# A change to a kernel

A Trainium2 kernel in raw Bass. Each change is traced through the code before it is run; then its result is given, and at the end why.

## The inputs

From the reference program:

~~~python
D_MODEL = 2048
BATCH = 1
SEQ = 256
DEPTH = 2
GRID_W = 64
CTX_LEN = 256
D_MIX = D_MODEL
SGU_WIDTH = D_MIX // 2
SGU_GROUPS = 8
SGU_GROUP_DIM = SGU_WIDTH // SGU_GROUPS
CHUNK = 128
ATTN_WIDTH = D_MIX - SGU_WIDTH
HEAD_DIM = 128
N_Q_HEADS = ATTN_WIDTH // HEAD_DIM
N_KV_HEADS = 2
KV_WIDTH = N_KV_HEADS * HEAD_DIM
Q_BLOCK = 128
ROPE_THETA = 10000.0
EPS = 1e-6
SPLIT_POINTS = (
    SGU_WIDTH,
    2 * SGU_WIDTH,
    3 * SGU_WIDTH,
    3 * SGU_WIDTH + ATTN_WIDTH,
    3 * SGU_WIDTH + ATTN_WIDTH + KV_WIDTH,
    3 * SGU_WIDTH + ATTN_WIDTH + 2 * KV_WIDTH,
)
KV_START = SPLIT_POINTS[3]
KV_END = SPLIT_POINTS[5]
D_IN = SPLIT_POINTS[5] + ATTN_WIDTH
DEPTH_2 = 4
N_MIXERS = 4
N_SSD = (DEPTH_2 + 3) // 4
N_FOX = (DEPTH_2 + 2) // 4
N_MLA = (DEPTH_2 + 1) // 4
N_S5 = DEPTH_2 // 4
ALPHA = (2.0 * DEPTH_2) ** 0.25
BETA = (8.0 * DEPTH_2) ** -0.25
LN_EPS = 1e-5
RMS_EPS = 1e-6
SSD_EXPAND = 2
SSD_D_INNER = SSD_EXPAND * D_MODEL
SSD_HEADDIM = 64
SSD_GROUPS = 8
def setup_inputs(seed=0):
    out = dict(first_inputs(seed))
    for name, value in second_inputs(seed + 1).items():
        if name != "x":
            out[name + "_2"] = value
    return out
def setup_inputs(seed=0):
    import zlib
    import numpy as np
    out = dict(_drawn_inputs(seed))
    spreads = {}
    factors = {'ctx': 5.32,
     'norm_w': 8.0,
     'b_mod': 6.511,
     'b_sgu': 8.0,
     'v_norm_w': 8.0,
     'q_norm_w': 8.0,
     'k_norm_w': 8.0,
     'ssd_conv_b_2': 200.0,
     'ssd_d_2': 200.0,
     'ssd_norm_w_2': 64.0,
     'mla_q_norm_2': 8.0,
     'mla_kv_norm_2': 8.0,
     's5_lambda_re_2': 64.0,
     's5_lambda_im_2': 64.0,
     's5_log_step_2': 64.0,
     's5_b_re_2': 64.0,
     's5_b_im_2': 64.0,
     's5_c_re_2': 64.0,
     's5_c_im_2': 64.0,
     's5_d_2': 8.0,
     's5_w_glu_2': 3.788,
     's5_b_glu_2': 64.0,
     'ssd_a_log_2': 2.813}
    for name, (base, spread) in spreads.items():
        noise = np.random.default_rng([zlib.crc32(name.encode()), seed]).standard_normal(out[name].shape)
        drawn = base * np.exp(spread * noise) if base else spread * noise
        out[name] = jnp.asarray(drawn.astype(out[name].dtype))
    for name, factor in factors.items():
        out[name] = (out[name] * factor).astype(out[name].dtype)
    return out
~~~

## The kernel

This version passes the check below. Parts that the changes do not touch are left out, as marked.

~~~python
import math
from contextlib import ExitStack
from dataclasses import dataclass, field
from typing import Any, Callable
import numpy as np
import concourse.bass as bass
from concourse import mybir
F32 = mybir.dt.float32
F32R = mybir.dt.float32r
I32 = mybir.dt.int32
ACT = mybir.ActivationFunctionType
ALU = mybir.AluOpType
# ... lines 13 to 16 left out
T = 256
TT = 2 * T
# ... lines 19 to 22 left out
N_Q, N_KV = 8, 2
# ... lines 24 to 55 left out
    at, out = 0, {}
# ... lines 57 to 63 left out
    def __init__(self, sem, count=0):
        self.sem, self.count = sem, count
# ... lines 66 to 71 left out
        self.sem, self.base = sem, base
    def at(self, n):
        return self.base + n
class Order:
    def __init__(self, eng, sem):
        self.eng, self.sem, self.n = eng, sem, 0
# ... lines 78 to 96 left out
    at, out = 0, {}
# ... lines 98 to 111 left out
LAYER_ORDER = [(name, i) for name in "kv" for i in range(N_KV)] \
    + [(name, h) for h in range(N_Q) for name in ("q", "zb")] \
    + [(name, i) for i in range(SGU_GROUPS) for name in ("vg", "u")] + [("za", i) for i in range(SGU_GROUPS)]
LAYER_PLACE = dict(vg=("gate_in", 0), u=("gate_in", 8), za=("gate_in", 16), q=("attn_in", 0), k=("attn_in", 8),
                   v=("attn_in", 10), zb=("attn_in", 12))
# ... lines 117 to 170 left out
def mla_units(first):
    out = []
    for name, h in MLA_ORDER:
# ... lines 174 to 176 left out
        elif block % 2 == 0:
# ... lines 178 to 231 left out
class Block:
    kt: int
    width: int
# ... lines 235 to 260 left out
def build(nc, ins, out):
    with ExitStack() as ctx:
# ... lines 263 to 290 left out
        psum_all = ctx.enter_context(nc.psum_tensor("psum_all", [P, 8 * 512], F32))
        psum = [psum_all[:, i * 512:(i + 1) * 512] for i in range(8)]
# ... lines 293 to 375 left out
        def flow(blocks, banks=4, late=0, tensor_side=None, scalar_early=None, vector_side=None,
# ... lines 377 to 380 left out
            for g, item in enumerate(blocks):
# ... lines 382 to 386 left out
                elif item:
# ... lines 388 to 396 left out
            for j, block in enumerate(b for b in blocks if isinstance(b, Block)):
                place = j % banks if block.place is None else block.place
                block.bank, block.both = psum[place][:, 0:block.width], psum[place].rearrange("p (v t) -> p v t", v=2)
# ... lines 400 to 410 left out
            def multiply(pe, block, tiles, g):
# ... lines 412 to 419 left out
                for kk in tiles:
# ... lines 421 to 426 left out
                    if block.wide:
                        pe.matmul(block.both, w_hi[:, n % RING, cols], block.rhs(kk, BOTH, block.width),
                                  start=(kk == 0), stop=False)
                    else:
                        pe.matmul(sums, w_hi[:, n % RING, cols], block.rhs(kk, HIGH, block.width),
                                  start=(kk == 0), stop=False)
                        pe.matmul(sums, w_hi[:, n % RING, cols], block.rhs(kk, LOW, block.width),
                                  start=False, stop=False)
                    last = pe.matmul(sums, w_lo[:, n % RING, cols], block.rhs(kk, HIGH, block.width),
# ... lines 436 to 440 left out
            def tensor(pe):
# ... lines 442 to 445 left out
                elif before:
                    before.begin_tensor(pe)
                for g, item in list(enumerate(blocks))[opened:]:
                    if isinstance(item, Part):
                        piece(g)
                    elif item:
# ... lines 452 to 465 left out
            def scalar(act):
                if opened:
                    before.open_scalar(act, lambda n: split_hi(act, n0 + n))
                elif before:
# ... lines 470 to 484 left out
            def vector(dve):
                if opened:
                    before.open_vector(dve, lambda n: split_lo(dve, n0 + n))
                elif before:
# ... lines 489 to 753 left out
        def tile_of(a, first, k, width, offset):
            at = (first + k) * width + offset
# ... lines 756 to 1072 left out
                dve.reduce_sum(self.cols[:, 0:4], self.sums, AX_X).then_inc(self.spread.sem, 1)
                dve.wait_ge(self.rooted.sem, self.rooted.at(1))
                dve.reciprocal(self.cols[:, 8:12], self.cols[:, 4:8]).then_inc(self.inverted.sem, 1)
                dve.wait_ge(self.turned.sem, self.turned.at(1))
                n = len(self.pairs)
                for i in range(n + 2):
                    if i < n:
                        self.scale(dve, i)
                    if 0 < i <= n:
                        dve.wait_ge(self.scaled.sem, self.scaled.at(i))
                        self.whole_vector(dve, i - 1)
                    if i >= 2:
                        self.make_low(dve, i - 2)
                        split((i - 2) // 2)
            def wait_tile(self, pe, k):
                pe.wait_ge(self.low.sem, self.low.at(k // 2 * 2 + 2))
        class Tokens(Hand):
            def __init__(self):
                self.high, self.low = signal("tiles_high", KT), signal("tiles_low", KT)
            def split_high(self, act, b):
                act.wait_ge(taken["dve"], self.counts[b])
                act.activation(tile_of(act_hi, 0, b, T, 0), xT[:, b, :], ACT.Copy).then_inc(self.high.sem, 1)
            def split_low(self, dve, b):
                dve.wait_ge(self.high.sem, self.high.at(b + 1))
                dve.tensor_tensor(tile_of(act_lo, 0, b, T, 0), xT[:, b, :], tile_of(act_hi, 0, b, T, 0).bitcast(F32),
                                  ALU.subtract).then_inc(self.low.sem, 1)
            def wait_tile(self, pe, k):
                pe.wait_ge(self.low.sem, self.low.at(k + 1))
            def scalar(self, act, r):
                if 1 <= r < KT:
                    self.split_high(act, r - 1)
            def vector(self, dve, r):
                if 1 <= r < KT:
                    self.split_low(dve, r - 1)
            def begin_scalar(self, act, split):
                self.split_high(act, KT - 1)
            def begin_vector(self, dve, split):
                self.split_low(dve, KT - 1)
        class LayerSlots:
            def __init__(self, lead, lag, turn):
                at = self.at = {block: g + lead for g, block in enumerate(LAYER_ORDER)}
                n = self.n_in = len(LAYER_ORDER) + lead
                def by_slot(first, behind):
                    return {at[first, i] + behind: i for i in range(16) if (first, i) in at}
                self.k_stats, self.k_root, self.k_norm = by_slot("k", 1), by_slot("k", 2), by_slot("k", 2)
                self.k_spin, self.k_rope = by_slot("k", turn), by_slot("k", turn + 1)
                self.v_turn, self.v_copy = by_slot("v", 1), by_slot("v", 2)
                self.q_stats, self.q_rope = by_slot("q", 1), by_slot("q", 2)
                self.score, self.maximum = by_slot("q", 2), by_slot("q", 3)
                self.exp = self.normalise = by_slot("q", 3 + lag)
                self.p_turn, self.p_copy = by_slot("q", 3 + 2 * lag), by_slot("q", 4 + 2 * lag)
                self.mix, self.gate = by_slot("q", 4 + 2 * lag), by_slot("q", 5 + 2 * lag)
                self.head_split = by_slot("q", 6 + 2 * lag)
                self.s_turn, self.s_stats = by_slot("vg", 1), by_slot("vg", 2)
                self.s_copy, self.s_mix, self.s_add = by_slot("vg", 3), by_slot("vg", 3), by_slot("vg", 4)
                self.s_gate, self.s_split = by_slot("za", 1), {min(at["za", i] + 2, n): [] for i in range(8)}
                for i in range(8):
                    self.s_split[min(at["za", i] + 2, n)].append(i)
        def layer_flow(layer, before, behind):
            last = layer == DEPTH - 1
            width = T if last else TT
            chunks, parts = width // P, width // T
            lag = 1 if last else 0
            lead = LEAD["gate_in1"] if last else 3 * QUARTERED
            at_slot = LayerSlots(lead, lag, 2 if last else 3)
            at, n_in = at_slot.at, at_slot.n_in
            u, zb = at_work(f"u{layer}", [P, 8, width], 16), at_work(f"zb{layer}", [P, 8, width], 32)
            q = at_work(f"q{layer}", [P, 2, width], 48)
            k = at_work(f"k{layer}", [P, N_KV, TT], 52)
            v_raw, v_t = at_work(f"v{layer}", [P, TT], 56), at_work(f"v_t{layer}", [P, N_KV, TT], 58)
            probs = [at_work(f"probs{layer}_{i}", [P, 2, TT // (i + 1)], 62 + 4 * i) for i in range(parts)]
            probs_t = [at_work(f"probs_t{layer}_{i}", [P, 4 // (i + 1), T], 68 + 4 * i) for i in range(parts)]
            sq, root = at_work(f"qk_sq{layer}", [P, TT], 74), at_work(f"k_root{layer}", [P, TT], 76)
            spin = at_work(f"qk_spin{layer}", [P, T], 78)
            stat = [at_work(f"head_stat{layer}_{s}", [P, 32], 79 + 0.125 * s) for s in range(2)]
            s_stat = at_work(f"sgu_stat{layer}", [P, 16], 79.5)
            w_sgu = at_work(f"w_sgu{layer}", [P, SGU_GROUPS, CHUNK], 48)
            b_sgu = at_work(f"b_sgu{layer}", [P, SGU_GROUPS, CHUNK], 52)
            vg, vg_t = at_work(f"vg{layer}", [P, width], 56), at_work(f"vg_t{layer}", [P, width], 74)
            s_mixed = at_work(f"s_mixed{layer}", [P, width], 76)
# ... lines 1153 to 1162 stand in the diff
                signal(("head_" if n in ("v_turned", "v_copied") else "layer_") + n, N_KV) for n in names)
            names = ("q_stats", "q_rooted", "q_roped", "scored", "maxima", "exps", "normed", "p_turned", "p_copied",
                     "mixed", "gated", "y_high", "y_low")
            (q_stats, q_rooted, q_roped, scored, maxima, exps, normed, p_turned, p_copied, mixed, gated, head_high,
             head_low) = (signal("head_" + n, H) for n in names)
            names = ("s_turned", "s_squared", "s_rooted", "s_copied", "s_mixed", "s_added", "s_gated", "s_high")
            s_turned, s_squared, s_rooted, s_copied, s_mixed_done, s_added, s_gated, s_high = (
                signal("layer_" + n, G) for n in names)
            s_low = signal("layer_s_low", G)
            sgu_landed = [signal(f"sgu_landed{i}", 16) for i in range(2)]
            def tokens(c):
                return slice(c * P, c * P + P)
            def k_sum(pe, j):
                pe.wait_ge(taken["act"], blocks[at["k", j]].count)
                if j:
                    pe.wait_ge(k_rooted.sem, k_rooted.at(j))
                pe.matmul(psum[4], const("over_128"), sq[:, :], start=True, stop=True).then_inc(k_stats.sem, 1)
            def k_turn(pe, j):
                pe.wait_ge(k_normed.sem, k_normed.at(j + 1))
                if j:
                    pe.wait_ge(k_roped.sem, k_roped.at(j))
                pe.matmul(psum[5][:, 0:T], const("rotate"), k[:, j, 0:T], start=True, stop=True).then_inc(k_spun.sem, 1)
            def turn_v(pe, j):
                pe.wait_ge(taken["act"], blocks[at["v", j]].count)
                if j:
                    pe.wait_ge(v_copied.sem, v_copied.at(j))
                for c in range(4):
                    one = pe.transpose(psum[2][:, tokens(c)], v_raw[:, tokens(c)], const("ident"))
                one.then_inc(v_turned.sem, 1)
            def q_sum_and_turn(pe, h):
                pe.wait_ge(taken["act"], blocks[at["q", h]].count)
                if h == 0:
# ... lines 1195 to 1202 stand in the diff
                                    start=True, stop=True)
                one.then_inc(q_stats.sem, 1)
            def score(pe, h):
                pe.wait_ge(q_roped.sem, q_roped.at(h + 1))
                if h:
                    pe.wait_ge(exps.sem, exps.at(h))
                    if not last:
                        pe.wait_ge(p_copied.sem, p_copied.at(h))
                kv = h // (N_Q // N_KV)
                for tile in range(2):
                    one = pe.matmul(psum[2 + tile], q[:, h % 2, tokens(tile)], k[:, kv, :], start=True, stop=True)
                for tile in range(2 if not last else 0):
                    one = pe.matmul(psum[4][:, tile * T:tile * T + T], q[:, h % 2, tokens(2 + tile)], k[:, kv, T:TT],
                                    start=True, stop=True)
                one.then_inc(scored.sem, 1)
            def turn_probs(pe, h):
                pe.wait_ge(normed.sem, normed.at(h + 1))
                if last and h:
                    pe.wait_ge(p_copied.sem, p_copied.at(h))
                for tile in range(2):
                    for c in range(4):
                        col = c * T + tile * P
                        one = pe.transpose(psum[p_bank[col // 512]][:, col % 512:col % 512 + P],
                                           probs[0][:, tile, tokens(c)], const("ident"))
                for tile in range(2 if not last else 0):
                    for c in range(2):
                        col = c * T + tile * P
                        one = pe.transpose(psum[4][:, col:col + P], probs[1][:, tile, tokens(c)], const("ident"))
                one.then_inc(p_turned.sem, 1)
# ... lines 1232 to 1246 stand in the diff
                pe.wait_ge(taken["act"], blocks[at["vg", g]].count)
                if g:
                    pe.wait_ge(s_copied.sem, s_copied.at(g))
                elif not last:
                    pe.wait_ge(p_copied.sem, p_copied.at(H))
                for c in range(chunks):
                    one = pe.transpose(psum[s_bank][:, tokens(c)], vg[:, tokens(c)], const("ident"))
                one.then_inc(s_turned.sem, 1)
            def s_multiply(pe, g):
                for landed in sgu_landed:
                    pe.wait_ge(landed.sem, landed.at(16))
                pe.wait_ge(s_copied.sem, s_copied.at(g + 1))
                if g:
                    pe.wait_ge(s_added.sem, s_added.at(g))
                else:
                    pe.wait_ge(*((exps.sem, exps.at(H)) if last else (p_copied.sem, p_copied.at(H))))
                for c in range(chunks):
                    one = pe.matmul(psum[3][:, tokens(c)], vg_t[:, tokens(c)], w_sgu[:, g, :], start=True, stop=True)
                one.then_inc(s_mixed_done.sem, 1)
            def tensor_side(pe, g):
                if g in at_slot.mix:
                    mix(pe, at_slot.mix[g])
                if g in at_slot.score:
                    score(pe, at_slot.score[g])
                if g in at_slot.p_turn:
                    turn_probs(pe, at_slot.p_turn[g])
                if g in at_slot.v_turn:
                    turn_v(pe, at_slot.v_turn[g])
                if g in at_slot.k_stats:
                    k_sum(pe, at_slot.k_stats[g])
                if g in at_slot.k_spin:
                    k_turn(pe, at_slot.k_spin[g])
                if g in at_slot.q_stats:
                    q_sum_and_turn(pe, at_slot.q_stats[g])
                if g in at_slot.s_mix:
                    s_multiply(pe, at_slot.s_mix[g])
                if g in at_slot.s_turn:
                    s_transpose(pe, at_slot.s_turn[g])
            def copy_probs(act, h):
                act.wait_ge(p_turned.sem, p_turned.at(h + 1))
                if h:
                    act.wait_ge(mixed.sem, mixed.at(h))
                flat = probs_t[0][:, :, :].rearrange("p c t -> p (c t)")
                for c in range(2):
                    one = act.activation(flat[:, c * 512:(c + 1) * 512], psum[p_bank[c]], ACT.Copy)
                if not last:
                    one = act.activation(probs_t[1][:, :, :].rearrange("p c t -> p (c t)"), psum[4], ACT.Copy)
                one.then_inc(p_copied.sem, 1)
            def exponential(act, h):
                s = stat[h % 2]
                act.wait_ge(maxima.sem, maxima.at(h + 1))
                if h:
                    act.wait_ge(p_turned.sem, p_turned.at(h))
                for tile in range(2):
                    one = act.activation(probs[0][:, tile, :], psum[2 + tile], ACT.Exp, bias=s[:, 8 + tile:9 + tile],
                                         scale=s[:, tile:tile + 1], accum_out=s[:, 12 + tile:13 + tile])
                for tile in range(2 if not last else 0):
                    one = act.activation(probs[1][:, tile, :], psum[4][:, tile * T:tile * T + T], ACT.Exp,
                                         bias=s[:, 10 + tile:11 + tile], scale=s[:, 2 + tile:3 + tile],
                                         accum_out=s[:, 14 + tile:15 + tile])
                one.then_inc(exps.sem, 1)
            def load_sgu(act):
                act.wait_ge(scored.sem, scored.at(H))
                act.dma_start(w_sgu[:, :, :], ins["w_sgu"][layer]).then_inc(sgu_landed[0].sem, 16)
                act.dma_start(b_sgu[:, :, :].rearrange("p g c -> p (g c)"),
                              ins["b_sgu"][layer, 0].partition_broadcast(P)).then_inc(sgu_landed[1].sem, 16)
            def scalar_early(act, g):
                if at_slot.maximum.get(g) == H - 1:
                    load_sgu(act)
                if g in at_slot.p_copy and (last or at_slot.p_copy[g] < H - 1):
                    copy_probs(act, at_slot.p_copy[g])
                if g in at_slot.k_root:
                    j = at_slot.k_root[g]
                    act.wait_ge(k_stats.sem, k_stats.at(j + 1))
                    if j:
                        act.wait_ge(k_normed.sem, k_normed.at(j))
                    act.activation(root[:, :], psum[4], ACT.Sqrt, bias=const("eps_rms")).then_inc(k_rooted.sem, 1)
                if g in at_slot.v_copy:
                    j = at_slot.v_copy[g]
                    act.wait_ge(v_turned.sem, v_turned.at(j + 1))
                    act.activation(v_t[:, j, :], psum[2], ACT.Copy).then_inc(v_copied.sem, 1)
                if g in at_slot.q_rope:
                    h = at_slot.q_rope[g]
                    act.wait_ge(q_stats.sem, q_stats.at(h + 1))
                    if h >= 2:
                        act.wait_ge(exps.sem, exps.at(h - 1))
                    act.activation(stat[h % 2][:, 16:16 + chunks], psum[5][:, T:T + chunks], ACT.Sqrt,
                                   bias=const("eps_rms"), scale=1.0 / P).then_inc(q_rooted.sem, 1)
                if g in at_slot.exp:
                    exponential(act, at_slot.exp[g])
                if g in at_slot.s_copy:
                    i = at_slot.s_copy[g]
                    act.wait_ge(s_rooted.sem, s_rooted.at(i + 1))
                    for c in range(chunks):
                        one = act.activation(vg_t[:, tokens(c)], psum[s_bank][:, tokens(c)], ACT.Copy,
                                             scale=s_stat[:, 8 + c:9 + c])
                    one.then_inc(s_copied.sem, 1)
                if g in at_slot.s_stats:
# ... lines 1345 to 1347 left out
                        act.wait_ge(s_mixed_done.sem, s_mixed_done.at(i))
                    for c in range(chunks):
                        one = act.activation(vg_t[:, tokens(c)], psum[s_bank][:, tokens(c)], ACT.Square,
                                             accum_out=s_stat[:, c:c + 1])
                    one.then_inc(order["scalar"].sem, 1)
                    act.wait_ge(order["scalar"].sem, order["scalar"].step())
                    act.activation(s_stat[:, 4:4 + chunks], s_stat[:, 0:chunks], ACT.Sqrt, bias=const("eps_rms"),
                                   scale=1.0 / P).then_inc(s_squared.sem, 1)
                if last and g in at_slot.head_split:
                    head_split_high(act, at_slot.head_split[g])
                if last and g < n_in:
                    for i in at_slot.s_split.get(g, ()):
                        s_split_high(act, i)
                if not last and g == n_in:
                    for h in range(FIRST_HEADS, H):
                        head_split_high(act, h)
                    for i in range(G):
                        s_split_high(act, i)
            def scalar_first(act, g):
                if not last and at_slot.p_copy.get(g) == H - 1:
                    copy_probs(act, H - 1)
                if last and g == n_in:
                    for i in at_slot.s_split[g]:
                        s_split_high(act, i)
                if not last and g == n_in:
                    for h in range(FIRST_HEADS):
                        head_split_high(act, h)
            def head_split_high(act, h):
                act.wait_ge(gated.sem, gated.at(h + 1))
                act.activation(y_hi[:, 8 + h, :], zb[:, h, :], ACT.Copy).then_inc(head_high.sem, 1)
            def s_split_high(act, i):
                act.wait_ge(s_gated.sem, s_gated.at(i + 1))
                act.activation(y_hi[:, i, :], u[:, i, :], ACT.Copy).then_inc(s_high.sem, 1)
            def k_scale(dve, j):
                dve.wait_ge(k_rooted.sem, k_rooted.at(j + 1))
                dve.reciprocal(root[:, :], root[:, :]).then_inc(order["vector"].sem, 1)
                dve.wait_ge(order["vector"].sem, order["vector"].step())
                dve.scalar_tensor_tensor(out=k[:, j, :], in0=k[:, j, :], scalar=param("k_norm_w", layer, layer + 1),
                                         in1=root[:, :], op0=ALU.mult, op1=ALU.mult).then_inc(k_normed.sem, 1)
            def turn_forth(dve, x):
                ordered = order["vector"]
                dve.tensor_tensor(spin[:, :], psum[5][:, 0:T], const("sin"), ALU.mult)
                dve.tensor_tensor(x, x, const("cos"), ALU.mult).then_inc(ordered.sem, 1)
                dve.wait_ge(ordered.sem, ordered.step())
                return dve.tensor_tensor(x, x, spin[:, :], ALU.add)
            def k_rope(dve, j):
                dve.wait_ge(k_spun.sem, k_spun.at(j + 1))
                turn_forth(dve, k[:, j, 0:T]).then_inc(k_roped.sem, 1)
                dve.wait_ge(k_roped.sem, k_roped.at(j + 1))
            def q_rope(dve, h):
                ordered = order["vector"]
                s = stat[h % 2]
                dve.wait_ge(q_rooted.sem, q_rooted.at(h + 1))
                dve.reciprocal(s[:, 20:20 + chunks], s[:, 16:16 + chunks]).then_inc(ordered.sem, 1)
                dve.wait_ge(ordered.sem, ordered.step())
                dve.tensor_scalar(s[:, 0:chunks], s[:, 20:20 + chunks], P ** -0.5, None, ALU.mult)
                turn_forth(dve, q[:, h % 2, 0:T]).then_inc(q_roped.sem, 1)
                dve.wait_ge(q_roped.sem, q_roped.at(h + 1))
            def maximum(dve, h):
                ordered = order["vector"]
                s = stat[h % 2]
                dve.wait_ge(scored.sem, scored.at(h + 1))
                for tile in range(2):
                    one = dve.reduce_max(s[:, 4 + tile:5 + tile], psum[2 + tile], AX_X)
                for tile in range(2 if not last else 0):
                    one = dve.reduce_max(s[:, 6 + tile:7 + tile], psum[4][:, tile * T:tile * T + T], AX_X)
                one.then_inc(ordered.sem, 1)
                dve.wait_ge(ordered.sem, ordered.step())
                dve.scalar_tensor_tensor(out=s[:, 8:8 + chunks], in0=s[:, 4:4 + chunks], scalar=-1.0,
                                         in1=s[:, 0:chunks], op0=ALU.mult, op1=ALU.mult).then_inc(maxima.sem, 1)
            def normalise(dve, h):
                ordered = order["vector"]
                s = stat[h % 2]
                dve.wait_ge(exps.sem, exps.at(h + 1))
                dve.reciprocal(s[:, 24:24 + chunks], s[:, 12:12 + chunks]).then_inc(ordered.sem, 1)
                dve.wait_ge(ordered.sem, ordered.step())
                for c in range(chunks):
                    p = probs[c // 2][:, c % 2, :]
                    one = dve.tensor_scalar(p, p, s[:, 24 + c:25 + c], None, ALU.mult)
                one.then_inc(normed.sem, 1)
# ... lines 1428 to 1434 stand in the diff
            def s_finish(dve, i):
                dve.wait_ge(s_mixed_done.sem, s_mixed_done.at(i + 1))
                dve.wait_ge(taken["act"], blocks[at["u", i]].count)
                if i == 0:
                    dve.wait_ge(k_normed.sem, k_normed.at(N_KV))
                mixed_v = s_mixed[:, :].rearrange("p (c t) -> p c t", t=CHUNK)
                bias = b_sgu[:, i, :].unsqueeze(1).broadcast_to([P, chunks, CHUNK])
                col = PARAM_AT["v_norm_w"][0] + layer * SGU_GROUPS + i
                if i:
                    dve.wait_ge(order["vector"].sem, order["vector"].n)
                dve.scalar_tensor_tensor(out=mixed_v, in0=psum[3][:, 0:width].rearrange("p (c t) -> p c t", t=CHUNK),
                                         scalar=params[:, col:col + 1], in1=bias, op0=ALU.mult, op1=ALU.add) \
                   .then_inc(s_added.sem, 1)
                dve.wait_ge(s_added.sem, s_added.at(i + 1))
                dve.tensor_tensor(u[:, i, :], u[:, i, :], s_mixed[:, :], ALU.mult).then_inc(order["vector"].sem, 1)
                order["vector"].step()
            def s_gate(dve, i):
                dve.wait_ge(taken["act"], blocks[at["za", i]].count)
                dve.wait_ge(order["vector"].sem, order["vector"].n)
                dve.tensor_tensor(u[:, i, :], u[:, i, :], za[i % 2][:, :], ALU.mult).then_inc(s_gated.sem, 1)
            def head_split_low(dve, h):
                dve.wait_ge(head_high.sem, head_high.at(h + 1))
                dve.tensor_tensor(y_lo[:, 8 + h, :], zb[:, h, :], y_hi[:, 8 + h, :].bitcast(F32), ALU.subtract) \
                   .then_inc(head_low.sem, 1)
            def s_split_low(dve, i):
                dve.wait_ge(s_high.sem, s_high.at(i + 1))
                dve.tensor_tensor(y_lo[:, i, :], u[:, i, :], y_hi[:, i, :].bitcast(F32), ALU.subtract) \
                   .then_inc(s_low.sem, 1)
            def vector_side(dve, g):
                if g in at_slot.gate:
                    gate(dve, at_slot.gate[g])
                if g in at_slot.k_rope:
                    k_rope(dve, at_slot.k_rope[g])
                if g in at_slot.k_norm:
                    k_scale(dve, at_slot.k_norm[g])
                if g in at_slot.q_rope:
                    q_rope(dve, at_slot.q_rope[g])
                if last and g in at_slot.normalise:
                    normalise(dve, at_slot.normalise[g])
                if g in at_slot.maximum:
                    maximum(dve, at_slot.maximum[g])
                if not last and g in at_slot.normalise:
                    normalise(dve, at_slot.normalise[g])
                if g in at_slot.s_stats:
                    s_scale(dve, at_slot.s_stats[g])
                if g in at_slot.s_add:
                    s_finish(dve, at_slot.s_add[g])
                if g in at_slot.s_gate and not (last and g == n_in):
                    s_gate(dve, at_slot.s_gate[g])
                if last and g in at_slot.head_split:
                    head_split_low(dve, at_slot.head_split[g])
                if last and g < n_in:
                    for i in at_slot.s_split.get(g, ()):
                        s_split_low(dve, i)
                if not last and g == n_in:
                    for h in range(FIRST_HEADS, H):
                        head_split_low(dve, h)
                    for i in range(G):
                        s_split_low(dve, i)
            def vector_first(dve, g):
                if last and g == n_in:
                    s_gate(dve, at_slot.s_gate[g])
                    for i in at_slot.s_split[g]:
                        s_split_low(dve, i)
                if not last and g == n_in:
                    for h in range(FIRST_HEADS):
                        head_split_low(dve, h)
            def take_k(j):
                def take(act, ps):
                    if j:
                        act.wait_ge(k_stats.sem, k_stats.at(j))
                    act.activation(sq[:, :], ps, ACT.Square)
                    return act.activation(k[:, j, :], ps, ACT.Copy)
                return take
            def take_v(j):
                def take(act, ps):
                    if j:
                        act.wait_ge(v_turned.sem, v_turned.at(j))
                    return act.activation(v_raw[:, :], ps, ACT.Copy)
                return take
            def take_q(h):
                def take(act, ps):
                    if h == 0:
                        act.wait_ge(k_stats.sem, k_stats.at(N_KV))
# ... lines 1519 to 1522 left out
                    act.activation(sq[:, 0:width], ps, ACT.Square)
                    return act.activation(q[:, h % 2, :], ps, ACT.Copy, scale=param("q_norm_w", layer, layer + 1))
                return take
            def take_vg(i):
                def take(act, ps):
                    act.wait_ge(*((s_turned.sem, s_turned.at(i)) if i else (v_turned.sem, v_turned.at(N_KV))))
# ... lines 1529 to 1538 left out
            def take_zb(h):
                return lambda act, ps: act.activation(zb[:, h, :], ps, ACT.Silu)
# ... lines 1541 to 1551 left out
            def both(kk, part, w):
                if not last:
                    return act_parts[:, part, kk * TT:kk * TT + w]
# ... lines 1555 to 1559 left out
            def result(kk, part, w):
# ... lines 1561 to 1563 left out
                return act_parts[:, part, at * TT:at * TT + TT]
# ... lines 1565 to 1569 left out
            takes = dict(k=take_k, v=take_v, q=take_q, vg=take_vg, za=take_za, u=take_u, zb=take_zb)
            blocks = [Block(KT, TT if name in "kv" else width, both, takes[name](i),
                            wait=None if (name, i) != LAYER_ORDER[0] else before.wait_tile,
                            shape=in_halves if last and name in "kv" else None) for name, i in LAYER_ORDER]
# ... lines 1574 to 1576 left out
            blocks += [Block(KT, width, result, add_gated(b), "dve", None if b else wait_result) for b in range(KT)]
# ... lines 1578 to 1592 left out
        def log1p(ordered, dve, out, e, t, part):
# ... lines 1594 to 1605 left out
            elif part in (1, 2):
# ... lines 1607 to 1631 left out
        def s5_coefficients_vector(dve, part):
# ... lines 1633 to 1658 left out
            elif part == 1:
# ... lines 1660 to 1665 left out
            elif part == 2:
# ... lines 1667 to 1764 left out
        def ssd():
            H, G, HG = SSD_HEADS, SSD_GROUPS, SSD_HEADS // SSD_GROUPS
# ... lines 1767 to 1792 left out
            gated, squared, summed = (signal("ssd_" + n, 4 * G) for n in ("gated", "squared", "summed"))
# ... lines 1794 to 1904 left out
            def scalar_early(act, slot):
# ... lines 1906 to 1926 left out
                for k in square_at.get(slot, ()):
                    act.wait_ge(gated.sem, gated.at(k + 1))
# ... lines 1929 to 1931 left out
            def decays(dve, step):
# ... lines 1933 to 1936 left out
                elif step == 1:
# ... lines 1938 to 1973 left out
            def vector_side(dve, slot):
# ... lines 1975 to 1978 left out
                for k in gate_at.get(slot, ()):
# ... lines 1980 to 1983 left out
                    dve.tensor_tensor(z, z, ys[:, k % 4, :], ALU.mult).then_inc(gated.sem, 1)
                for g in skip_at.get(slot, ()):
                    dve.wait_ge(y_ready.sem, y_ready.at(g + 1))
                    if g:
                        dve.wait_ge(gated.sem, gated.at(4 * g))
# ... lines 1989 to 2011 left out
                for g in scale_at.get(slot, ()):
# ... lines 2013 to 2016 left out
                    dve.wait_ge(gated.sem, gated.at(4 * g + 4))
# ... lines 2018 to 2087 left out
        class CausalHeads:
            def __init__(self, name, n, slots, last_slot, z_taken, y, probs, probs_t, stat, held, v_t, v_ready):
                self.n, self.slots, self.z_taken, self.v_t, self.v_ready = n, slots, z_taken, v_t, v_ready
                self.last_slot = last_slot
                self.y, self.probs, self.probs_t, self.stat, self.held = y, probs, probs_t, stat, held
# ... lines 2093 to 2095 left out
                self.p_turned, self.p_copied = signal("head_p_turned", n), signal("head_p_copied", n)
                self.mixed, self.gated = signal("head_mixed", n), signal("head_gated", n)
                self.high, self.low_ready = signal("head_y_high", n), signal("head_y_low", n)
                z_at, mix_at = slots["z"], slots["mix"]
                self.first_held = next(h for h in range(n) if z_at[h] > mix_at[h])
                self.o_held = signal("head_held", n - self.first_held)
                slots["hold"] = {h: mix_at[h] + 1 for h in range(self.first_held, n)}
                slots["gate"], slots["split"] = {}, {}
                for h in range(n):
                    before = slots["gate"][h - 1] if h else 0
                    slots["gate"][h] = min(max(mix_at[h] + 1, z_at[h] + 1, before + 1), last_slot)
# ... lines 2107 to 2109 left out
            def turn(self, pe, h):
                s = h % 2
                pe.wait_ge(self.normed.sem, self.normed.at(h + 1))
                if h:
                    pe.wait_ge(self.p_copied.sem, self.p_copied.at(h))
# ... lines 2115 to 2118 left out
            def mix(self, pe, h):
                self.v_ready(pe, h)
                pe.wait_ge(self.p_copied.sem, self.p_copied.at(h + 1))
                if h > self.first_held:
                    pe.wait_ge(self.o_held.sem, self.o_held.at(h - self.first_held))
                elif h:
                    pe.wait_ge(self.gated.sem, self.gated.at(h))
                pt = self.probs_t[h % 2]
                pe.matmul(psum[7][:, 0:T], self.v_t(h, 0), pt[:, 0:T], start=True, stop=False)
                pe.matmul(psum[7][:, P:T], self.v_t(h, 1), pt[:, T:T + P], start=False, stop=True) \
# ... lines 2129 to 2140 left out
            def copy(self, act, h):
# ... lines 2142 to 2144 left out
                act.activation(self.probs_t[h % 2][:, :], psum[6][:, 0:T + P], ACT.Copy).then_inc(self.p_copied.sem, 1)
            def split_high(self, act, h):
                act.wait_ge(self.gated.sem, self.gated.at(h + 1))
# ... lines 2148 to 2169 left out
            def gate(self, dve, h):
# ... lines 2171 to 2177 left out
                dve.tensor_tensor(self.y[:, h, :], self.y[:, h, :], o, ALU.mult).then_inc(self.gated.sem, 1)
# ... lines 2179 to 2212 left out
        def fox():
# ... lines 2214 to 2220 left out
            probs_t = [at_work(f"fox_pt_{s}", [P, T + P], 47 + 1.5 * s) for s in range(2)]
            v_t = [at_work(f"fox_vt_{s}", [P, T], 50 + s) for s in range(2)]
# ... lines 2223 to 2239 left out
            heads = CausalHeads("fox", H, slots, n_in, lambda h: blocks[at["z", h]].count, y, probs, probs_t,
                                stat, held, lambda h, c: v_t[h % 2][:, c * P:(c + 1) * P],
# ... lines 2242 to 2266 left out
            def scalar_early(act, g):
# ... lines 2268 to 2284 left out
                for h in heads.heads_at("copy_v", g):
# ... lines 2286 to 2288 left out
                    act.activation(v_t[h % 2][:, :], psum[5][:, 0:T], ACT.Copy).then_inc(v_copied.sem, 1)
# ... lines 2290 to 2365 left out
        def mla():
            H, PAIR = MLA_HEADS, 2
# ... lines 2368 to 2376 left out
            v_t = at_work("mla_v_t", [P, 2, 2, PAIR, P], 69)
            probs = [at_work(f"mla_p_{s}", [P, T + P], 73 + 1.5 * s) for s in range(2)]
            probs_t = [at_work(f"mla_pt_{s}", [P, T + P], 76 + 1.5 * s) for s in range(2)]
# ... lines 2380 to 2403 left out
            heads = CausalHeads("mla", H, slots, n_in, lambda h: blocks[at["z", h]].count, y, probs, probs_t,
                                stat, held, lambda h, c: v_t[:, h // 2 % 2, c, h % 2, :],
# ... lines 2406 to 2560 left out
            def multiply_values(pe, unit, bank):
                pe.wait_ge(low_ready.sem, low_ready.at(2))
                for chunk in range(2):
                    out = bank[:, chunk * T:(chunk + 1) * T].rearrange("p (h d) -> p h d", d=P)
                    tokens = slice(chunk * P, chunk * P + P)
                    for kk in range(4):
                        w, w_rest = (x[:, unit % RING, :].rearrange("p (h k d) -> p h k d", k=4, d=P)[:, :, kk, :]
                                     for x in (w_hi, w_lo))
                        pe.matmul(out, lat_hi[:, 4 + kk, tokens], w, start=(kk == 0), stop=False)
                        pe.matmul(out, lat_lo[:, 4 + kk, tokens], w, start=False, stop=False)
                        last = pe.matmul(out, lat_hi[:, 4 + kk, tokens], w_rest, start=False, stop=(kk == 3))
# ... lines 2572 to 2580 left out
            def take_values(h):
                def take(act, ps):
                    if h >= 4:
                        act.wait_ge(heads.mixed.sem, heads.mixed.at(h - 2))
                    return act.activation(v_t[:, h // 2 % 2, :, :, :].rearrange("p c h d -> p (c h d)"), ps, ACT.Copy)
# ... lines 2586 to 2589 left out
            for name, h in MLA_ORDER:
# ... lines 2591 to 2593 left out
                elif name == "k_pe":
                    blocks.append(Block(KT, T, act_rhs(T), take_into(k_pe[:, :])))
                elif name == "z":
                    blocks.append(Block(KT, T, act_rhs(T), take_z(h)))
                elif name == "q_pe":
                    blocks.append(Block(4, T, latent(0), take_into(q_pe[:, h, :]), wait=wait_latent(0)))
                elif name == "v":
                    blocks.append(Block(8, TT, None, take_values(h), products=multiply_values))
# ... lines 2602 to 2609 left out
        def s5():
# ... lines 2611 to 2630 left out
            names = ("widened", "wide_ready", "turned", "rounded", "fraction", "tables",
                     "driven", "drive_read", "scanned", "evolved", "now_made", "now_ready", "observed", "summed",
                     "whole", "y_high", "y_low", "halved", "gated", "high2", "low2")
            (widened, wide_ready, turned, rounded, fraction, tables, driven, drive_read, scanned,
             evolved, now_made, now_ready, observed, summed, whole, y_high, y_low, halved, gated, high2, low2) = (
# ... lines 2636 to 2753 left out
            def high_out(act, b):
                act.wait_ge(gated.sem, gated.at(b + 1))
# ... lines 2756 to 2818 left out
            def gate(dve, b):
                dve.wait_ge(taken["act"], blocks[first_glu + b].count)
                dve.wait_ge(halved.sem, halved.at(b + 1))
                dve.tensor_tensor(glu[:, b, :], glu[:, b, :], z[:, b, :], ALU.mult).then_inc(gated.sem, 1)
# ... lines 2823 to 3047 left out
~~~

## The check

Each version is built for the chip and then run in the instruction-level simulator with its race detector on. The run must end, and the outputs must be finite and agree with the reference within bounds. A version can fail by a data race, a semaphore race, a deadlock, NaN or inf, wrong values, a read of memory that it has not written, or a refusal by the build. The simulator fills memory that was never written with NaN and refuses most reads of bytes that still belong to an earlier tile.

## Change 1, to the kernel above

~~~diff
--- before.py
+++ after.py
@@ -1153,10 +1153,10 @@
             za = [at_work(f"za{layer}_{s}", [P, width], 62 + 2 * s) for s in range(2)]
             if last:
                 y_hi, y_lo = (a[:, KT * T:2 * KT * T].rearrange("p (k t) -> p k t", t=T) for a in (act_hi, act_lo))
-                p_bank, s_bank = (6, 7), 4
+                p_bank, s_bank, mix_at = (6, 7), 4, psum[4][:, T:TT]
             else:
                 y_hi, y_lo = (a[:, :].rearrange("p (k t) -> p k t", t=TT) for a in (act_hi, act_lo))
-                p_bank, s_bank = (2, 3), 2
+                p_bank, s_bank, mix_at = (2, 3), 2, psum[5]
             H, G = N_Q, SGU_GROUPS
             names = ("k_stats", "k_rooted", "k_normed", "k_spun", "k_roped", "v_turned", "v_copied")
             k_stats, k_rooted, k_normed, k_spun, k_roped, v_turned, v_copied = (
@@ -1195,8 +1195,8 @@
                     pe.wait_ge(k_roped.sem, k_roped.at(N_KV))
                 if h >= 1:
                     pe.wait_ge(q_roped.sem, q_roped.at(h))
-                if h >= 3 - 1 + lag:
-                    pe.wait_ge(gated.sem, gated.at(h - 1 - lag))
+                if not last and h >= 2:
+                    pe.wait_ge(gated.sem, gated.at(h - 1))
                 pe.matmul(psum[5][:, 0:T], const("rotate"), q[:, h % 2, 0:T], start=True, stop=True)
                 for c in range(chunks):
                     one = pe.matmul(psum[5][:, T + c:T + c + 1], sq[:, tokens(c)], const("ones", 0, 1),
@@ -1232,15 +1232,16 @@
             def mix(pe, h):
                 pe.wait_ge(p_copied.sem, p_copied.at(h + 1))
                 pe.wait_ge(v_copied.sem, v_copied.at(N_KV))
-                pe.wait_ge(q_roped.sem, q_roped.at(min(h + 2 + lag, H)))
+                if not last:
+                    pe.wait_ge(q_roped.sem, q_roped.at(min(h + 2, H)))
                 if h:
                     pe.wait_ge(gated.sem, gated.at(h))
                 kv = h // (N_Q // N_KV)
                 for c in range(4):
-                    one = pe.matmul(psum[5][:, 0:T], v_t[:, kv, tokens(c)], probs_t[0][:, c, :],
+                    one = pe.matmul(mix_at[:, 0:T], v_t[:, kv, tokens(c)], probs_t[0][:, c, :],
                                     start=(c == 0), stop=(c == 3))
                 for c in range(2 if not last else 0):
-                    one = pe.matmul(psum[5][:, T:TT], v_t[:, kv, tokens(2 + c)], probs_t[1][:, c, :],
+                    one = pe.matmul(mix_at[:, T:TT], v_t[:, kv, tokens(2 + c)], probs_t[1][:, c, :],
                                     start=(c == 0), stop=(c == 1))
                 one.then_inc(mixed.sem, 1)
             def s_transpose(pe, g):
@@ -1428,7 +1429,7 @@
             def gate(dve, h):
                 dve.wait_ge(mixed.sem, mixed.at(h + 1))
                 dve.wait_ge(taken["act"], blocks[at["zb", h]].count)
-                dve.tensor_tensor(zb[:, h, :], zb[:, h, :], psum[5][:, 0:width], ALU.mult).then_inc(gated.sem, 1)
+                dve.tensor_tensor(zb[:, h, :], zb[:, h, :], mix_at[:, 0:width], ALU.mult).then_inc(gated.sem, 1)
             def s_scale(dve, i):
                 dve.wait_ge(s_squared.sem, s_squared.at(i + 1))
                 dve.reciprocal(s_stat[:, 8:8 + chunks], s_stat[:, 4:4 + chunks]).then_inc(s_rooted.sem, 1)
~~~

### Trace

1. The diff, hunk by hunk.
- Hunk 1: the new name `mix_at` is `psum[4][:, T:TT]` (bank 4, columns 256..511) in the last layer and `psum[5]` otherwise. `s_bank` stays 4 in the last layer.
- Hunk 2: `q_sum_and_turn` keeps its `gated` wait only when `not last`, as `gated.at(h - 1)` for h >= 2.
- Hunk 3: `mix` drops its `q_roped` wait in the last layer and writes `mix_at`.
- Hunk 4: `gate` reads `mix_at[:, 0:width]`.

2. Layer 0 equivalence. There `lag` = 0, so the old condition `h >= 3 - 1 + lag` was h >= 2 with `gated.at(h - 1)`. The new line gives the same values. `min(h + 2 + lag, H)` becomes `min(h + 2, H)`, also equal. `mix_at` is the whole of bank 5, so `[:, 0:T]` and `[:, T:TT]` are the old addresses. Layer 0 is unchanged.

3. Shapes in the last layer. `width` = 256 and `mix_at` has 256 columns. `mix_at[:, 0:T]` is 256 fp32 in bank 4, under one bank. The gate's `mix_at[:, 0:width]` is the same 256 columns, with one PSUM input and one SBUF input on VectorE. The second mix loop, which would need `mix_at[:, T:TT]`, has range 0. The operands are legal.

4. Slots in the last layer, leaving out the constant `lead`. `LAYER_ORDER` gives k at 0,1, v at 2,3, q_h at 4+2h, zb_h at 5+2h, vg_i at 20+2i, u_i at 21+2i and za_i from 36. With `lag` = 1:
- q_stats is 5+2h and score is 6+2h.
- exp is 8+2h, p_turn 9+2h, p_copy and mix 10+2h, gate 11+2h, head_split 12+2h.
- s_turn is 21+2i, s_stats 22+2i, s_copy 23+2i.

5. Does bank 5 lose protection for q sums? In the last layer bank 5 now holds the rotate product and the sum columns from `k_turn` and `q_sum_and_turn`. The next q write waits `q_roped.at(h)`, which VectorE raises after reading columns 0:T, itself after `q_rooted`, which follows ScalarE's read of the sum columns. For h = 1 that is one completed rope, for h = 7 seven. For h = 0 the `k_roped.at(N_KV)` wait is present. No mix result sits there any more, so the removed `gated` wait guarded nothing else in that bank.

6. Is bank 4 free of k statistics before mix(0)? `k_sum` writes all of `psum[4]` and ScalarE reads it for `k_rooted`. `k_scale` waits `k_rooted`, and VectorE later raises `q_roped`. `score` on TensorE waits `q_roped.at(1)` before mix(0) at slot 10. Both k reads have finished.

7. Mix against its own gate. mix(h) waits `gated.at(h)`, so gate(h-1) has read columns 256..511 before the overwrite: mix(1) needs 1, mix(4) needs 4, mix(7) needs 7. gate(h) waits `mixed.at(h + 1)`. This closes byte reuse between heads.

8. Do the written-bits harm the sum? A mix group is four consecutive matmuls on TensorE, `start=(c == 0)`. `s_transpose` writes columns 0..255 of the same bank, but cannot fall between them in TensorE's program order. Clearing bits leaves data alone, so a finished mix result survives a later transpose. Values are safe as far as columns go.

9. Who else uses bank 4 late in the last layer? `s_transpose` writes `psum[4][:, tokens(c)]` for c = 0,1. ScalarE reads the same columns in the Square of s_stats and in s_copy. Mix runs until slot 24 and its gates until 25, while the sgu transposes start at 21. The two uses overlap in slots 21 to 25, with disjoint columns but one bank and all four quadrants.

10. Question: is ScalarE's Square for i = 0 (slot 22) ordered with mix(6) on TensorE (slot 22)?
- On TensorE, mix(6) comes after `s_transpose(0)`. Its waits are `p_copied.at(7)`, `v_copied.at(N_KV)` and `gated.at(6)`.
- On ScalarE slot 22, `scalar_early` does `copy_probs(6)` first, raising `p_copied` to 7, then `exponential(7)`, then the Square on `psum[s_bank]`.
- The increment that releases mix(6) therefore precedes the Square. In the other direction, `exponential(7)` waits `maxima.at(8)` and `p_turned.at(7)`, neither raised by mix(6).
- Lines 1345 to 1347 are left out; the printed part shows a wait on `s_mixed_done`, for a prior multiply. No printed wait on `mixed.at(7)` stands there.
TensorE writes bank 4 while ScalarE may read bank 4.

11. Question: is gate(5) (VectorE, slot 21) ordered with `s_transpose(0)` (TensorE, slot 21)? The transpose waits only on `taken["act"]` for vg0; `if g:` is false and `elif not last` is false. TensorE's `gated.at(6)` wait belongs to mix(6) at slot 22. ScalarE's head split at slot 20 waits only `gated.at(5)`, which covers gates 0 to 4. The weight-split waits in `multiply` are left out and might order this pair, so it is weaker than step 10.

12. A third pair: gate(6) on VectorE reads bank 4 after mixed = 7, while ScalarE's Square(0) may still read the bank. `s_scale(0)` waits `s_squared`, but in `vector_side` at slot 22 it precedes gate(6) at 23. That orders Square(0) before gate(6). It does not order Square(0) before mix(6), which is already released.

13. Does slot 24 repeat it? mix(7) waits `p_copied.at(8)`, raised early in ScalarE's slot 24, so s_copy(0) at slot 23 is behind it. Square(1), later in ScalarE's slot 24, is not. The same open pair returns.

14. Weight of the columns. The Trainium skill's PSUM page states that two different engines on one bank and quadrant at once collide even at disjoint columns, with wrong reads and an error, and that PSUM must be guarded by bank rather than address. The removed waits do not cause this; the new placement beside `s_bank` = 4 does.

15. Ranking. No byte overlap, deadlock or unwritten read appears, and removed waits cost nothing in bank 5. The one fault is the unordered sharing of bank 4 in the last layer, first clear between mix(6) and the Square of group 0. The forecast is a PSUM bank conflict reported as a data race. The remaining doubt is whether a left-out wait orders the pair or the detector compares only bytes.

Verdict before the run: it fails with a data race (chance of passing: 37 in 100).

### Result

The version failed with a data race.

~~~text
PsumBankConflict: PSUM bank conflict (core 0): PE WRITE(psum_all) and the earlier DVE READ(psum_all) both use PSUM bank 4, partitions 0-31, and nothing orders them: the earlier instruction is DVE instruction #848 and engine PE is only synchronized with DVE instructions through #844.
Prior Instruction I-10966 : DVE TensorTensor wait:S[taken_by_scalar]>=60 out=[dt.float32@zb1_6453_set+1280:[[2048, 128], [1, 256]]] in=[dt.float32@zb1_6453_set+1280:[[2048, 128], [1, 256]], dt.float32@psum_all_set+2304:[[4096, 128], [1, 256]]] op=AluOpType.mult  update:S[head_gated]++1
Current Instruction I-7829 :  PE Matmult wait:S[taken_by_scalar]>=65 out=[dt.float32@psum_all_set+2048:[[4096, 128], [1, 128]]] in=[dt.float32@consts_50_set:[[2180, 128], [1, 128]], dt.float32@vg1_6468_set:[[256, 128], [1, 128]]] start_tensor_calc=True stop_tensor_calc=True is_transpose=True tile_size=(128, 128) tile_position=(0, 0) 
~~~

## Trying a fix

Step 11 found this pair. The prior read, at `zb1` +1280 = 5 × 256 and `psum_all` +2304 = 4 × 512 + 256, is `gate(5)`, DVE #848. The PE write at +2048 is `s_transpose(0)`, which waits only for `taken` 65; PE knows DVE through #844.

~~~diff
--- before.py
+++ after.py
@@ -1154,5 +1154,5 @@
             if last:
                 y_hi, y_lo = (a[:, KT * T:2 * KT * T].rearrange("p (k t) -> p k t", t=T) for a in (act_hi, act_lo))
-                p_bank, s_bank, mix_at = (6, 7), 4, psum[4][:, T:TT]
+                p_bank, s_bank, mix_at = (6, 7), 5, psum[4][:, T:TT]
             else:
                 y_hi, y_lo = (a[:, :].rearrange("p (k t) -> p k t", t=TT) for a in (act_hi, act_lo))
~~~

Bank 4 keeps the mixes, bank 5 takes the sgu transposes, so the pairs of steps 10 to 13 part too. TensorE's `score(7)`, before `s_transpose(0)`, waits `q_roped.at(8)`, behind ScalarE's and VectorE's last rope reads of bank 5. `s_multiply(7)` waits `s_copied.at(8)` before TensorE moves on. No count or allocation changes. The remaining risk is a left-out user of bank 5, or an order that the removed waits also supplied. Chance of passing: 88 in 100.

The patched version passed the check.

The run confirms that giving the SGU transposes bank 5 removes the reported conflict and that no other fault stops the check; the patched version was not run on a chip. The patch cures the fault and adds no wait. It alters only `s_bank` on one line of the change, and keeps the new `mix_at` and the removed waits. Layer 0 already held the two uses in banks 2 and 5, so it needs no mending.

## Why change 1 failed

The deciding rule, from the message and the Trainium skill's PSUM page, is per bank and quadrant, not per byte. The page measures a TensorE write with a VectorE read colliding at disjoint columns. If the two overlap in time on a chip, the same page has the collision raise an error, and the read can return wrong data (not run). Before the change the last layer needed no wait between these two accesses: head results were in bank 5 and SGU transposes in bank 4.

The trace in hindsight. The forecast was right. Step 9 decided it by placing mixes, gates and transposes in one bank, and step 11 named the exact reported pair.

The ranking was off. Step 11's "so it is weaker than step 10" and step 15's "first clear between mix(6) and the Square" do not match the message, which reports step 11's pair first.

The result settles step 11's doubt about the left-out waits in `multiply`: they do not order this pair. It also settles step 15's doubt whether the detector compares only bytes: the message goes by bank and partitions. Step 10's pair rests partly on left-out lines, and no run tested it alone. The patched version does not have it, because the Square then reads bank 5 and the mix writes bank 4.

To carry over. When a change moves a PSUM result into free columns of another bank, list every engine's accesses to that whole bank over the result's lifetime. Find an order, by one wait or a chain of waits, for each cross-engine pair that shares a quadrant of the bank, starting with the first use by the bank's other owner.
